# A change to a kernel

A Trainium2 kernel in Tile. Each change is traced through the code before it is run; then its result is given, and at the end why.

## The inputs

From the reference program:

~~~python
D_MODEL = 1024
BATCH = 1
SEQ = 512
DEPTH = 1
F32 = jnp.float32
EPS = 1e-6
MEM_LEN = 256
GRID_W = 64
CONV_W = 3
ML_HEADS = 4
ML_HEAD_DIM = 128
ML_WIDTH = ML_HEADS * ML_HEAD_DIM
ML_CHUNK = 64
NA_HEADS = 8
NA_HEAD_DIM = 64
NA_WIDTH = NA_HEADS * NA_HEAD_DIM
NA_WIN_ROWS_MAX = 8
NA_WIN_COLS = 16
XA_HEADS = 4
XA_HEAD_DIM = 128
XA_WIDTH = XA_HEADS * XA_HEAD_DIM
N_BRANCHES = 3
D_FF = 2816
IN_SPLITS = (ML_WIDTH, ML_WIDTH, ML_WIDTH, ML_WIDTH, 4 * ML_HEADS, 3 * NA_WIDTH, XA_WIDTH, N_BRANCHES * D_MODEL)
IN_WIDTH = sum(IN_SPLITS)
NEG_INIT = -1e30
kernel_name = "hybrid_mlstm_natten_memxattn_block"
_drawn_inputs = setup_inputs
def setup_inputs(seed: int = 0) -> dict:
    key = jax.random.key(seed)
    ks = jax.random.split(key, 24)
    def dense(k, shape, fan_in):
        return jax.random.normal(k, shape, F32) * (fan_in ** -0.5)
    def gain(k, shape):
        return 1.0 + 0.05 * jax.random.normal(k, shape, F32)
    def small(k, shape, scale):
        return scale * jax.random.normal(k, shape, F32)
    L = DEPTH
    return {
        "x": jax.random.normal(ks[0], (BATCH, SEQ, D_MODEL), F32),
        "mem": jax.random.normal(ks[1], (BATCH, MEM_LEN, D_MODEL), F32),
        "mix_norm_g": gain(ks[2], (L, D_MODEL)),
        "w_in": dense(ks[3], (L, D_MODEL, IN_WIDTH), D_MODEL),
        "b_ml_igate": small(ks[4], (L, 2, ML_HEADS), 0.1),
        "b_ml_fgate": jnp.linspace(3.0, 6.0, ML_HEADS, dtype=F32) + small(ks[5], (L, 2, ML_HEADS), 0.1),
        "w_ml_conv": dense(ks[6], (L, CONV_W, 2 * ML_WIDTH), CONV_W),
        "b_ml_conv": small(ks[7], (L, 2 * ML_WIDTH), 0.02),
        "ml_norm_g": gain(ks[8], (L, ML_WIDTH)),
        "na_rpb": small(ks[9], (L, NA_HEADS, 2 * NA_WIN_ROWS_MAX - 1, 2 * NA_WIN_COLS - 1), 0.1),
        "mem_norm_g": gain(ks[10], (L, D_MODEL)),
        "w_mem_kv": dense(ks[11], (L, D_MODEL, 2 * XA_WIDTH), D_MODEL),
        "b_merge_gate": small(ks[12], (L, N_BRANCHES * D_MODEL), 0.02),
        "w_br_ml": dense(ks[13], (L, ML_WIDTH, D_MODEL), ML_WIDTH),
        "w_br_na": dense(ks[14], (L, NA_WIDTH, D_MODEL), NA_WIDTH),
        "w_br_xa": dense(ks[15], (L, XA_WIDTH, D_MODEL), XA_WIDTH),
        "w_out": dense(ks[16], (L, D_MODEL, D_MODEL), D_MODEL),
        "ffn_norm_g": gain(ks[17], (L, D_MODEL)),
        "w_ffn_up": dense(ks[18], (L, D_MODEL, 2 * D_FF), D_MODEL),
        "w_ffn_conv": dense(ks[19], (L, CONV_W, D_FF), CONV_W),
        "b_ffn_conv": small(ks[20], (L, D_FF), 0.02),
        "w_ffn_down": dense(ks[21], (L, D_FF, D_MODEL), D_FF),
        "final_norm_g": gain(ks[22], (D_MODEL,)),
    }
def setup_inputs(seed=0):
    import zlib
    import numpy as np
    out = dict(_drawn_inputs(seed))
    spreads = {}
    factors = {'b_ml_igate': 36.913,
     'b_ml_conv': 8.0,
     'ml_norm_g': 14.486,
     'na_rpb': 26.037,
     'mem_norm_g': 8.0,
     'b_merge_gate': 8.0,
     'b_ffn_conv': 16.286,
     'ffn_norm_g': 4.592}
    for name, (base, spread) in spreads.items():
        noise = np.random.default_rng([zlib.crc32(name.encode()), seed]).standard_normal(out[name].shape)
        drawn = base * np.exp(spread * noise) if base else spread * noise
        out[name] = __import__('jax').numpy.asarray(drawn.astype(out[name].dtype))
    for name, factor in factors.items():
        out[name] = (out[name] * factor).astype(out[name].dtype)
    return out
~~~

## The kernel

This version passes the check below. Parts that the changes do not touch are left out, as marked.

~~~python
import math
from contextlib import ExitStack
import numpy as np
import concourse.bass as bass
import concourse.tile as tile
from concourse import mybir
from concourse.masks import make_identity
from concourse._compat import with_exitstack
F32 = mybir.dt.float32
F32R = mybir.dt.float32r
AF = mybir.ActivationFunctionType
ALU = mybir.AluOpType
AX = mybir.AxisListType
P = 128
S = 512
D = 1024
KT = D // P
NT = S // P
M = 256
DFF = 2816
FT = DFF // P
HF = FT // 2
HB = (HF + 1) // 2
Hf = S // 2
NU = 15
WARM = 14
RM, RB = 0.7, 1.25
RATE = 1.0
EPS = 1e-6
NEG = -1e30
BW = 1088
GAP = 16
HI256 = 48
HWD, HWT = 544, 576
UNIT = 2112
ROWS, GW = 8, 64
CW = (0, 8, 24, 32)
C_ML = (128.0 ** -0.5) / 4.0
XSC = 128.0 ** -0.5
GK = math.sqrt(2.0 / math.pi) * 0.044715
GC = 1.0 / 0.044715
TMC, TMK = (272, 512, 256), (4, 2, 4)
CUTS = ((0, 128, 256, 512, 1024), (0, 1024))
VEC = {}
# ... lines 45 to 49 left out
NVEC = _o
PRODUCTS = (("B11", "T3"), ("B21", "T2", "T1", "T4", "B22"))
QUARTERS = ("B11", "B12", "B21", "B22")
def block_list():
    L = []
    for i in range(4):
        L.append((("mlq", i), 1024))
    for f in range(4):
        L.append((("mlk", f), 1024))
    for c in range(3):
        for h in range(8 // TMK[c]):
            L.append((("tm", c, h), TMK[c] * TMC[c]))
    for n in ("xaq", "o", "memk", "memv", "naq", "nak"):
        for f in range(4):
            L.append(((n, f), 1024))
    for br in range(3):
        for fp in range(4):
            for f in (2 * fp, 2 * fp + 1) if br < 2 else range(8 if fp == 0 else 0):
                L.append((("g", br, f), 1024))
            L.append((("br", br, fp), 1024))
    for f in range(8):
        L.append((("out", f), 1024))
    for hh in range(2):
        for f in range(HF * hh, HF * (hh + 1)):
            L.append((("ua", f), 1024))
            L.append((("uu", f), 1024))
        for p in PRODUCTS[hh]:
            for i in range(HB):
                L.append((("dn", p, i), min(2, HF - 2 * i) * 512))
    return L
BLOCKS = block_list()
BINDEX = {}
# ... lines 82 to 88 left out
QSIZE = P * 512 * HF
QOFF = {}
for _n in QUARTERS:
    QOFF[_n] = _off
    _off += QSIZE
WTOTAL = _off
BCOLS = {n: (lambda k: P) for n in ("mlk", "o", "xaq", "memk", "naq", "nak", "g", "out", "ua", "uu")}
BCOLS.update({n: (lambda k: 512) for n in ("mlq", "memv", "dn")})
BCOLS["tm"] = lambda k: TMC[k[1]]
BCOLS["br"] = lambda k: 256
@with_exitstack
def hybrid_block(ctx, tc, xg, xT, memT, wflat, vecs, gbias, nabias, out):
    nc = tc.nc
    V, A, G, PE, SY = nc.vector, nc.scalar, nc.gpsimd, nc.tensor, nc.sync
    cp = ctx.enter_context(tc.tile_pool(name="cp", bufs=1))
    wp = ctx.enter_context(tc.tile_pool(name="wp", bufs=3))
    up = ctx.enter_context(tc.tile_pool(name="up", bufs=NU))
    sp = ctx.enter_context(tc.tile_pool(name="sp", bufs=7))
    tp = ctx.enter_context(tc.tile_pool(name="tp", bufs=2))
    mmp = ctx.enter_context(tc.tile_pool(name="mmp", bufs=4, space=bass.MemoryType.PSUM))
    atp = ctx.enter_context(tc.tile_pool(name="atp", bufs=4, space=bass.MemoryType.PSUM))
    dp = ctx.enter_context(tc.tile_pool(name="dp", bufs=1, space=bass.MemoryType.DRAM))
    uid = [0]
    def nm(s):
        uid[0] += 1
        return f"{s}_{uid[0]}"
    def unit(dt=F32):
        return up.tile([P, UNIT], dt, tag="unit", name=nm("u"))
    def scr(n=512):
        return sp.tile([P, S], F32, tag="scr", name=nm("s"))[:, :n]
    def tiny(n):
        return tp.tile([P, 32], F32, tag="tiny", name=nm("y"), bufs=12)[:, :n]
    def mmps():
        return mmp.tile([P, 512], F32, tag="mm", name=nm("mm"))
    def atps():
        return atp.tile([P, 512], F32, tag="at", name=nm("at"))
    wsum = {n: dp.tile([QSIZE], F32, name=f"wsum_{n}") for n in ("T1", "T2", "T3", "T4")}
    wide = lambda a: a.rearrange("(p n) -> p n", n=1024)
    quarter = lambda n: wsum[n] if n in wsum else wflat[QOFF[n]:QOFF[n] + QSIZE]
    def sum_steps():
        for d, n in (("T1", "B11"), ("T3", "B12")):
            A.dma_start(wide(wsum[d]), wide(quarter(n)))
            yield
        for d, n in (("T1", "B12"), ("T3", "B22")):
            G.dma_start(wide(wsum[d]), wide(quarter(n)), accum_op=ALU.add, max_dma_last_dim=8192)
            yield
        for d, n, m in (("T2", "T1", "B22"), ("T4", "T2", "B21")):
            G.dma_start(wide(wsum[d]), wide(quarter(n)))
            yield
            G.dma_start(wide(wsum[d]), wide(quarter(m)), accum_op=ALU.add, max_dma_last_dim=8192)
            yield
    sums = sum_steps()
    raws, split = {}, {}
    RAW_AHEAD, SPLIT_AHEAD = 3, 1
    st = {"raw": 0, "split": 0}
    def emit_raw(i):
        key, n = BLOCKS[i]
        _, off, _ = BINDEX[key]
        r = wp.tile([P, BW], F32, tag="raw", name=nm("wr"), bufs=3)
        raws[i] = r
        if i < 2:
            return [(r[:, a:b], wflat[off + P * a:off + P * b].rearrange("(p n) -> p n", p=P))
                    for a, b in zip(CUTS[i], CUTS[i][1:])]
        src = wflat
        if key[0] == "dn":
            src, off = (wsum[key[1]], off) if key[1] in wsum else (wflat, QOFF[key[1]] + off)
        SY.dma_start(r[:, :n], src[off:off + P * n].rearrange("(p n) -> p n", p=P))
    def halves(i):
        n, c = BLOCKS[i][1], BCOLS[BLOCKS[i][0][0]](BLOCKS[i][0])
        k = n // c
        k0 = k if n <= HWD else (k + 1) // 2
        return c, [(0, k0)] + ([(k0, k)] if k0 < k else [])
    def emit_split(i):
        key, n = BLOCKS[i]
        r = raws.pop(i)
        c, hs = halves(i)
        split[i] = []
        for a, b in hs:
            m = (b - a) * c
            h = wp.tile([P, HWT], F32R, tag="hi", name=nm("wh"), bufs=4)
            l = wp.tile([P, HWT], F32R, tag="lo", name=nm("wl"), bufs=4)
# ... lines 170 to 178 left out
            for k in range(a, b):
                q = slice((k - a) * c, (k - a + 1) * c)
                split[i].append((h[:, q], l[:, q]))
    def weights(key):
        i, _, n = BINDEX[key]
        while st["raw"] <= min(i + RAW_AHEAD, len(BLOCKS) - 1):
            emit_raw(st["raw"])
            st["raw"] += 1
        while st["split"] <= min(i + SPLIT_AHEAD, len(BLOCKS) - 1):
            emit_split(st["split"])
            st["split"] += 1
        return split.pop(i)
    def mm3(ps, lh, ll, rh, rl, start, stop):
        PE.matmul(ps, lh, rh, start=start, stop=False)
        PE.matmul(ps, lh, rl, start=False, stop=False)
        st["mm"] = PE.matmul(ps, ll, rh, start=False, stop=stop).ins
    def split_act(h, l, src, scale=1.0):
        A.activation(h, src, AF.Copy, scale=scale)
        V.scalar_tensor_tensor(l, src, scale, h.bitcast(F32), op0=ALU.mult, op1=ALU.subtract)
    vec = cp.tile([P, NVEC], F32, name="vec")
    gb = cp.tile([P, 16], F32, name="gbf")
    def vcol(name, i):
        o = VEC[name] + i
        return vec[:, o:o + 1]
    xk = []
    def load_x(k):
        if k < KT:
            t = scr()
            SY.dma_start(t, xT[k])
            xk.append(t)
    one = nc.const_aps.tensor(1.0, [P, 256], mybir.dt.bfloat16)
    pw = atps()
    for _ in range(WARM):
        PE.matmul(pw[:, :256], one[:, :P], one, start=True, stop=True)
    xgt = cp.tile([P, KT + S], F32, name="xgt")
# ... lines 214 to 231 left out
    A.activation(cp.tile([P, 2], F32, name="first"), nc.const_aps.tensor(1.0, [P, 2], F32), AF.Tanh)
    SY.dma_start(vec, vecs)
    cp.tile([P, GAP], F32, name="gap")
    ident = cp.tile([P, P], F32, name="ident")
    make_identity(nc, ident)
    ones = cp.tile([P, P], F32, name="ones")
    G.memset(ones, 1.0)
    onesr = cp.tile([P, P], F32R, name="onesr")
    G.memset(onesr.bitcast(F32), 1.0)
    nhalf = cp.tile([P, 16], F32, name="nhalf")
    G.memset(nhalf, -0.5)
    msk = []
    for d in range(2):
        sgn = 1 if d == 0 else -1
        m = cp.tile([P, P], F32, name=f"msk{d}")
        G.memset(m, 0.0)
        G.affine_select(out=m, in_=m, compare_op=ALU.is_ge, fill=NEG, base=0,
                        pattern=[[sgn, P]], channel_multiplier=-sgn)
        msk.append(m)
    pads = []
    for i in range(2):
        t = cp.tile([P, 514], F32, name=f"pad{i}")
# ... lines 254 to 256 left out
    mgbh = cp.tile([P, 24], F32, name="mgbh")
    V.tensor_scalar(mgbh, vec[:, VEC["mgb"]:VEC["mgb"] + 24], 0.5, None, op0=ALU.mult)
    ngh = cp.tile([P, 4], F32, name="ngh")
    V.tensor_scalar(ngh, vec[:, VEC["mlng"]:VEC["mlng"] + 4], 0.5, None, op0=ALU.mult)
    def two_parts(acc, ntok):
        h, l = [sp.tile([P, S], F32R, tag="scr", name=nm("s"))[:, :ntok] for _ in range(2)]
        A.activation(h, acc, AF.Copy)
        V.tensor_tensor(l, acc, h.bitcast(F32), op=ALU.subtract)
        return h, l
    def square_sums(parts, ntok):
        ps = atps()
        for i in range(2):
            st["mm"] = PE.matmul(ps[:, :ntok], onesr, parts[i], start=i == 0, stop=i == 1).ins
        return ps
    def rstd_cols(ps, ntok, tag, n=D):
        nt = ntok // P
        v, junk = tiny(nt), scr(P)
        for t in range(nt):
            V.tensor_tensor_reduce(junk, ps[:, t * P:(t + 1) * P], ident, 1.0 / n, 0.0, ALU.mult, ALU.add,
                                   accum_out=v[:, t:t + 1])
        col = cp.tile([P, nt], F32, name=f"rc_{tag}")
        st["pool"] = G.tensor_tensor(col, v, nhalf[:, :nt], op=ALU.pow).ins
        return col
    def rstd_wide(ps, ntok, tag, n=D):
        v, y = scr(ntok), scr(ntok)
        rb = cp.tile([P, ntok], F32, name=f"rb_{tag}", tag=f"rb{ntok}", bufs=1)
        A.activation(v, ps[:, :ntok], AF.Ln, scale=1.0 / n)
        A.activation(y, v, AF.Exp, scale=-0.5)
        V.scalar_tensor_tensor(v, ps[:, :ntok], -0.5 / n, y, op0=ALU.mult, op1=ALU.mult)
        V.tensor_tensor(v, v, y, op=ALU.mult)
        V.scalar_tensor_tensor(rb, v, 1.5, y, op0=ALU.add, op1=ALU.mult)
        return rb
    def row_parts(col, ntok):
        nt = ntok // P
        ch, cl = tp.tile([P, 32], F32R, tag="tiny", name=nm("y"), bufs=12)[:, :nt], tiny(nt)
        A.activation(ch, col, AF.Copy)
        V.tensor_tensor(cl, col, ch.bitcast(F32), op=ALU.subtract)
        dgs = []
        for c in (ch.bitcast(F32), cl):
            dg = sp.tile([P, S], F32R, tag="scr", name=nm("s"))[:, :ntok]
            for t in range(nt):
                V.tensor_scalar(dg[:, t * P:(t + 1) * P], ident, c[:, t:t + 1], None, op0=ALU.mult)
            dgs.append(dg)
        return dgs
    def rstd_row(col, ntok, tag):
        dgs = row_parts(col, ntok)
        pb = atps()
        for n, dg in enumerate(dgs):
            PE.matmul(pb[:, :ntok], onesr, dg, start=n == 0, stop=n == 1)
        rb = cp.tile([P, ntok], F32, name=f"rb_{tag}", tag=f"rb{ntok}", bufs=1)
        A.activation(rb, pb[:, :ntok], AF.Copy)
        return rb
    hx = [unit(F32R) for _ in range(4)]
    XH = [hx[k // 4 * 2][:, (k % 4) * S:(k % 4 + 1) * S] for k in range(KT)]
    XL = [hx[k // 4 * 2 + 1][:, (k % 4) * S:(k % 4 + 1) * S] for k in range(KT)]
    acc = cp.tile([P, S], F32, name="acc_x", tag="acc", bufs=1)
# ... lines 313 to 334 left out
    def x_low(h):
        V.scalar_tensor_tensor(XL[0][:, h], xk[0][:, h], xgt[:, 0:1], XH[0][:, h].bitcast(F32), op0=ALU.mult, op1=ALU.subtract)
    def x_square(k):
        if k == 0:
            A.activation(acc, xk[k], AF.Square)
        else:
            sq = scr()
            A.activation(sq, xk[k], AF.Square)
            V.scalar_tensor_tensor(acc, acc, EPS * D / P if k == 1 else 0.0, sq, op0=ALU.add, op1=ALU.add)
    norm = []
    late = []
    def flush():
        while late:
            late.pop(0)()
    def proj(key, XHs, XLs, n=S, at={}, ps=None):
        ws = weights(key)
        k0 = 0 if ps is None else 1
        if ps is None:
            ps = mmps()
        for k in range(k0, KT):
            mm3(ps[:, :n], ws[k][0], ws[k][1], XHs[k], XLs[k], k == 0, k == KT - 1)
            if k == 1:
                flush()
            if k in at:
                at[k]()
        return ps
    x_part(0)
# ... lines 362 to 396 left out
    rcc = cp.tile([P, NT], F32, name="rcc")
    V.tensor_scalar(rcc, rc, C_ML, None, op0=ALU.mult)
    npad = [0]
    def conv(ps, rbt, w, b, i, n):
        pad = pads[npad[0] % 2]
        npad[0] += 1
        V.tensor_tensor(pad[:, 1:513], ps, rbt, op=ALU.mult)
        t1 = scr()
        A.activation(t1, pad[:, 0:512], AF.Identity, scale=vcol(w, i), bias=vcol(b, i))
        V.scalar_tensor_tensor(t1, pad[:, 1:513], vcol(w, n + i), t1, op0=ALU.mult, op1=ALU.add)
        V.scalar_tensor_tensor(t1, pad[:, 2:514], vcol(w, 2 * n + i), t1, op0=ALU.mult, op1=ALU.add)
        return t1
    def silu2(dst, sl, c):
        th = scr()
        A.activation(th, c, AF.Tanh, scale=0.5)
        V.scalar_tensor_tensor(dst[:, sl], th, 1.0, c, op0=ALU.add, op1=ALU.mult)
# ... lines 413 to 419 left out
    MH = [mh_u[:, k * M:(k + 1) * M] for k in range(KT)]
    ML = [ml_u[:, k * M:(k + 1) * M] for k in range(KT)]
    macc = cp.tile([P, M], F32, name="acc_m")
    def mem_part(kp):
        t = scr()
        SY.dma_start(t.rearrange("p (k m) -> p k m", k=2), memT[:, 2 * kp:2 * kp + 2, :])
        sq = scr()
        A.activation(sq, t, AF.Square)
        for i in range(2):
            k = 2 * kp + i
            split_act(MH[k], ML[k], t[:, i * M:(i + 1) * M], vcol("mem_g", k))
            if k == 0:
                V.scalar_tensor_tensor(macc, sq[:, :M], EPS * D / P, sq[:, M:2 * M], op0=ALU.add, op1=ALU.add)
            elif k > 1:
                V.tensor_tensor(macc, macc, sq[:, i * M:(i + 1) * M], op=ALU.add)
    Gt = cp.tile([P, NT, 16], F32, name="Gt")
# ... lines 436 to 438 left out
    nav_d = dp.tile([S, 1024], F32R, name="nav_d")
    for c in range(3):
# ... lines 441 to 450 left out
        for t in range(NT):
# ... lines 452 to 458 left out
            if c > 0:
                nv = sp.tile([P, S], F32R, tag="scr", name=nm("nv"))[:, :512]
# ... lines 461 to 468 left out
    def load_vwin(hp):
        vw = unit(F32R)
        for b in range(4):
            for hf in range(2):
                i = 2 * b + hf
                for r in range(4):
                    G.dma_start(vw[r * 32:(r + 1) * 32, i * 256:(i + 1) * 256],
                                nav_v[hf, r, CW[b]:CW[b] + 32, hp * 256:(hp + 1) * 256])
        return vw
    ml = {}
    def ml_prep():
        gv = Gt.rearrange("p t (d k h) -> p t d k h", d=2, k=2)
        T4 = lambda a: a.rearrange("p (t d h) -> p t d h", t=4, d=2)
# ... lines 482 to 486 left out
        A.activation(e, af, AF.Exp, scale=-1.0)
        r = tiny(32)
        V.tensor_scalar(r, e, 2.0, None, op0=ALU.add)
        V.reciprocal(r, r)
        z = tiny(32)
        V.tensor_tensor(z, e, r, op=ALU.mult)
        z2 = tiny(32)
        V.tensor_tensor(z2, z, z, op=ALU.mult)
# ... lines 495 to 498 left out
        V.scalar_tensor_tensor(p, p, 1.0, z, op0=ALU.add, op1=ALU.mult)
        mn = tiny(32)
        V.tensor_scalar(mn, f, 0.0, None, op0=ALU.min)
        lf = cp.tile([P, 32], F32, name="lf")
        V.scalar_tensor_tensor(lf, p, -2.0, mn, op0=ALU.mult, op1=ALU.add)
        yield
        lfc = cp.tile([P, NT, 100], F32, name="lfc")
# ... lines 506 to 519 left out
        on = tp.tile([P, 2 * M], F32, tag="nab", name=nm("on"))
# ... lines 521 to 525 left out
        cu = tp.tile([P, 2 * M], F32, tag="nab", name=nm("cu"))
# ... lines 527 to 533 left out
        rd = dp.tile([2, 4, S], F32, name="rd")
# ... lines 535 to 545 left out
        em = cp.tile([P, NT, 36], F32, name="em")
        mc = cp.tile([P, NT, 36], F32, name="mc")
        A.activation(mc, pmv[:, :, 0:36], AF.Copy)
        A.activation(em, pmv[:, :, 0:36], AF.Exp, scale=-1.0)
        def spread():
# ... lines 551 to 554 left out
            tot = cp.tile([P, 4, 2, 4], F32, name="tot")
            V.tensor_copy(tot.rearrange("p t d h -> p (t d h)"), pt[:, :32])
            mh = cp.tile([P, 4, 2, 4], F32, name="mh")
            V.tensor_copy(mh.rearrange("p t d h -> p (t d h)"), pt[:, 64:96])
            V.tensor_tensor(tot, tot, mh, op=ALU.subtract)
            bi = cp.tile([P, 2, 4, 4], F32, name="bi")
            wt = cp.tile([P, 2, 4, 4], F32, name="wt")
            dec = cp.tile([P, 2, 2, 4], F32, name="dec")
# ... lines 563 to 569 left out
        ml.update(rd=rd, em=em)
        late.append(spread)
    def ml_all():
        yield from ml_prep()
        rd, em = ml["rd"], ml["em"]
        def load_R(h):
            R, rm = [], []
            for d in range(2):
                t = tp.tile([P, S], F32, tag="R", name=nm("R"), bufs=4)
                SY.dma_start(t, rd[d, h].partition_broadcast(P))
                R.append(t)
                rm.append(tp.tile([P, S], F32, tag="R", name=nm("R"), bufs=4))
            return R, rm
        def mask(R, rm):
            for d in range(2):
                with tc.issue_after(st["dve"]):
                    V.tensor_tensor(rm[d].rearrange("p (j c) -> p j c", j=4), R[d].rearrange("p (j c) -> p j c", j=4),
                                    msk[d].unsqueeze(1).to_broadcast([P, 4, P]), op=ALU.add)
        def keys(h):
# ... lines 589 to 595 left out
            C = u[:, 774:1548].rearrange("p (d c e) -> p d c e", d=2, c=3)
            def weigh():
                wt = ml["wt"]
                for d in range(2):
                    st["dve"] = V.tensor_tensor(wva[:, d], va[:, d:d + 3, h, 0:129],
                                                wt[:, d, d:d + 3, h:h + 1].to_broadcast([P, 3, 129]), op=ALU.mult).ins
# ... lines 602 to 620 left out
        def weights_J(h, J, R, rm):
# ... lines 622 to 626 left out
            E = tp.tile([P, 4, P], F32, tag="E", name=nm("E"))
# ... lines 628 to 637 left out
            return E, ps
        def values_J(h, J, E, ps, C, H, ss):
            js = slice(J * P, (J + 1) * P)
            pv = ps[:, :260].rearrange("p (d c) -> p d c", d=2)
# ... lines 642 to 654 left out
            A.activation(sq, H[:, js], AF.Square, accum_out=ss[:, J:J + 1])
        def normalise(H, ss):
            v = tiny(4)
            V.tensor_scalar(v, ss, 1.0 / 128.0, EPS, op0=ALU.mult, op1=ALU.add)
            rs = tiny(4)
            G.tensor_tensor(rs, v, nhalf[:, :4], op=ALU.pow)
            for J in range(NT):
                js = slice(J * P, (J + 1) * P)
                V.tensor_scalar(H[:, js], H[:, js], rs[:, J:J + 1], None, op0=ALU.mult)
        def emit_y(h, H):
            pt = atps()
            for J in range(NT):
                js = slice(J * P, (J + 1) * P)
                PE.transpose(pt[:, js], H[:, js], ident)
            y = scr()
            V.scalar_tensor_tensor(y, pt, ngh[:, h:h + 1], so[0][:, h * S:(h + 1) * S], op0=ALU.mult, op1=ALU.mult)
            hs = slice(h * S, (h + 1) * S)
            if not yml:
                yml.extend([unit(F32R), unit(F32R)])
            split_act(yml[0][:, hs], yml[1][:, hs], y)
        prev = None
        E = None
# ... lines 677 to 679 left out
        for h in range(4):
# ... lines 681 to 684 left out
            C = st_h[2]
            yield
            H = tp.tile([P, S], F32, tag="H", name=nm("H"), bufs=4)
            ss = tiny(4)
            mask(R, rm)
            E = weights_J(h, 0, R, rm)
            yield
            for J in range(1, NT):
# ... lines 693 to 697 left out
                E = E2
# ... lines 699 to 707 left out
    def na_all(nq, nk, vw0, yh, yl):
        QZ = [[tp.tile([P, S], F32R, tag="H", name=nm("QZ"), bufs=4) for _ in range(2)] for _ in range(2)]
# ... lines 710 to 712 left out
        def prep(hp):
            qn = nq[:, hp * S:(hp + 1) * S]
            kn = nk[:, hp * S:(hp + 1) * S]
            QL = QZ[hp % 2]
            QS, KS = [], []
            for e in range(2):
                own, oth = slice(64 * e, 64 * e + 64), slice(64 - 64 * e, 128 - 64 * e)
                q2 = tp.tile([P, S], F32R, tag="R", name=nm("QS"), bufs=4)
                k2 = tp.tile([P, S], F32R, tag="R", name=nm("KS"), bufs=4)
# ... lines 722 to 729 left out
        def bias_tile(i):
            bt = tp.tile([P, 2 * M], F32, tag="nab", name=nm("nab"))
            SY.dma_start(bt, nabias[i // 2, i % 2])
            return bt
        def scores(i, ops, bt):
            QS, KS, QL = ops
# ... lines 736 to 758 left out
        def transposes(i, sm):
# ... lines 760 to 763 left out
            for bl in range(2):
                w = tp.tile([P, 4, P], F32R, tag="E", name=nm("w")).rearrange("p a b -> p (a b)")
# ... lines 766 to 771 left out
        def values(i, pp, vw):
            e, bp = (i // 2) % 2, i % 2
            py = atps()
            for bl in range(2):
                for hf in range(2):
                    c = (2 * (2 * bp + bl) + hf) * 256 + e * P
                    PE.matmul(py[:, bl * 256:(bl + 1) * 256], vw[:, c:c + P], pp[bl][:, hf * 256:(hf + 1) * 256],
                              start=hf == 0, stop=hf == 1)
            return py
# ... lines 781 to 819 left out
    def xa_all(xq, mk, mv, yh, yl):
        rt = lambda: tp.tile([P, S], F32R, tag="R", name=nm("X"), bufs=4)
        vv = lambda a: a.rearrange("p (m c) -> p m c", m=2)
        def prep(h):
            q, k = (rt(), rt()), rt()
            split_act(q[0], q[1], xq[:, h * S:(h + 1) * S])
            k = (k[:, :M], k[:, M:])
            split_act(k[0], k[1], mk[:, h * M:(h + 1) * M])
            return q, k
        def prep_v(h):
            v = rt()
            v = (v[:, :M], v[:, M:])
            split_act(vv(v[0]), vv(v[1]), vv(mv)[:, :, h * P:(h + 1) * P])
            return v
# ... lines 834 to 852 left out
        def transposes(tq, sm, pT):
            pt = atps()
            for i in range(2):
                for hf in range(2):
                    PE.transpose(pt[:, (2 * hf + i) * P:(2 * hf + i + 1) * P],
                                 sm[:, i * M + hf * P:i * M + (hf + 1) * P], ident)
            for hf in range(2):
                ms = slice(tq * M, (tq + 1) * M)
                split_act(pT[hf][0][:, ms], pT[hf][1][:, ms], pt[:, hf * M:(hf + 1) * M])
        def values(h, v, pT):
            py = atps()
            for hf in range(2):
                vs = slice(hf * P, (hf + 1) * P)
                mm3(py, v[0][:, vs], v[1][:, vs], pT[hf][0], pT[hf][1], hf == 0, hf == 1)
            hs = slice(h * S, (h + 1) * S)
            split_act(yh[:, hs], yl[:, hs], py)
# ... lines 869 to 871 left out
        for h in range(4):
# ... lines 873 to 877 left out
            pT = [[sp.tile([P, S], F32R, tag="scr", name=nm("s"))[:, :S] for _ in range(2)] for _ in range(2)]
# ... lines 879 to 888 left out
    def step(n=1):
        quota[0] += n
        while quota[0] >= 1 and gens:
            try:
                next(gens[0])
                quota[0] -= 1
            except StopIteration:
                gens.pop(0)
        if not gens:
            quota[0] = 0.0
# ... lines 899 to 907 left out
    for f in range(4):
        ps = proj(("o", f), XH, XL)
        t = scr()
        V.tensor_tensor(t, ps, rb, op=ALU.mult)
        A.activation(t, t, AF.Tanh, scale=0.5)
        if f == 0:
            so.append(unit())
            msum = two_parts(macc, M)
        if f == 1:
            with tc.issue_after(st["mm"]):
                mps = square_sums(msum, M)
            mrb, mrc = rstd_wide(mps, M, "m"), rstd_cols(mps, M, "m")
        V.tensor_scalar(so[0][:, f * S:(f + 1) * S], t, 1.0, None, op0=ALU.add)
        if f % 2:
            next(sums)
# ... lines 923 to 925 left out
    for f in range(4):
        ps = proj(("memk", f), MH, ML, M)
        V.tensor_tensor(mk[:, f * M:(f + 1) * M], ps[:, :M], mrb, op=ALU.mult)
        if f == 1:
            next(sums)
        step(RM)
    pss = [mmps() for _ in range(2)]
    for i in range(4):
        if i == 1:
            next(sums)
        ws = weights(("memv", i))
        for t in range(2):
            tsl = slice(t * P, (t + 1) * P)
            for k in range(2):
                kk = 2 * i + k
                mm3(pss[t], MH[kk][:, tsl], ML[kk][:, tsl], ws[k][0], ws[k][1], kk == 0, kk == KT - 1)
        step(RM)
    for t in range(2):
        A.activation(mv[:, t * 512:(t + 1) * 512], pss[t], AF.Copy, scale=mrc[:, t:t + 1])
    nq, nk = unit(), unit()
    rv = lambda a: a.rearrange("p (r b c) -> p b r c", r=ROWS, b=4)
    for f in range(4):
        ps = proj(("naq", f), XH, XL)
        V.tensor_tensor(nq[:, f * S:(f + 1) * S].rearrange("p (b r c) -> p b r c", r=ROWS, b=4), rv(ps), rv(rb),
                        op=ALU.mult)
        if f % 3 == 0:
            next(sums)
        step(RB)
    for f in range(4):
        ps = proj(("nak", f), XH, XL)
        V.scalar_tensor_tensor(nk[:, f * S:(f + 1) * S], ps, 0.125, rb, op0=ALU.mult, op1=ALU.mult)
        if f % 2:
            next(sums)
        step(RB)
    mg = []
    mgv = lambda f: mg[f // 4][:, (f % 4) * S:(f % 4 + 1) * S]
    ys = {0: yml}
    tags = {0: ("ml_all",), 1: ("xa_all",), 2: ("na_all",)}
    def drain(names):
        while any(g.__name__ in names for g in gens):
            step(1)
# ... lines 967 to 975 left out
        def gate(f, t):
            ps = proj(("g", br, f), XH, XL, at={} if br else {3: lambda: step(RATE / 2)})
            V.tensor_tensor(t, ps, rb, op=ALU.mult)
            A.activation(t, t, AF.Tanh, scale=0.5, bias=mgbh[:, gi * 8 + f:gi * 8 + f + 1])
            step(1 if br else RATE / 2)
            return t
# ... lines 982 to 1007 left out
    GH = [mhu[k // 4 * 2][:, (k % 4) * S:(k % 4 + 1) * S] for k in range(KT)]
    GL = [mhu[k // 4 * 2 + 1][:, (k % 4) * S:(k % 4 + 1) * S] for k in range(KT)]
# ... lines 1010 to 1014 left out
    HH = [h2[k // 4 * 2][:, (k % 4) * S:(k % 4 + 1) * S] for k in range(KT)]
    HL = [h2[k // 4 * 2 + 1][:, (k % 4) * S:(k % 4 + 1) * S] for k in range(KT)]
    acc2 = cp.tile([P, S], F32, name="acc_2", tag="acc", bufs=1)
# ... lines 1018 to 1021 left out
        V.tensor_tensor(x2[f], ps, xr, op=ALU.add)
# ... lines 1023 to 1029 left out
    C = [unit(), unit()]
    def cv(t, f):
        o = t % 2 * D + f * S
        return C[t // 2][:, o:o + S]
    def turn(g):
        t, f = g % NT, g // NT
        pt = atps()
        for i in range(4):
            PE.transpose(pt[:, i * P:(i + 1) * P], x2[4 * f + i][:, t * P:(t + 1) * P], ident)
        A.activation(cv(t, f), pt, AF.Copy)
    pieces = [("R", 4), ("H", 4), ("nab", 2), ("E", 1)]
    r0 = [tp.tile([P, S], F32, tag=tag, name=nm("r"), **({} if n < 4 else {"bufs": 4})) for tag, k in pieces for n in [k] for _ in range(k)]
    one_, two_ = slice(0, Hf), slice(Hf, S)
    def parts():
        us = [unit(F32R) for _ in range(3)]
        at = lambda i: us[i // 8][:, i % 8 * Hf:(i % 8 + 1) * Hf]
        return [at(2 * k) for k in range(HF)], [at(2 * k + 1) for k in range(HF)]
    def product(name, ab, banks, first, hold=0, then={}):
        ah, al = ab
        ws = []
        for i in range(HB):
            ws += weights(("dn", name, i))
            if i == 0:
                flush()
            for g in then.get(i, ()):
                g()
            for k in range(2 * i, len(ws)):
                for t in range(2):
                    if k < HF - hold or t == 0:
                        tile_mm(ah[k], al[k], ws[k], banks[t], t, first and k == 0)
        for k in range(HF - hold, HF):
            tile_mm(ah[k], al[k], ws[k], banks[1], 1, first and k == 0)
    def tile_mm(ah, al, w, bank, t, start):
        ts = slice(t * P, (t + 1) * P)
        PE.matmul(bank, ah[:, ts], w[0], start=start, stop=False, skip_group_check=True)
        PE.matmul(bank, ah[:, ts], w[1], start=False, stop=False, skip_group_check=True)
        PE.matmul(bank, al[:, ts], w[0], start=False, stop=True, skip_group_check=True)
    def gather(banks, a, f, op):
        for t in range(2):
            c = cv(2 * a + t, f)
            V.tensor_tensor(c, c, banks[t], op=op)
    ss = [tiny(2) for _ in range(NT)]
    def squares(t, f):
        sq = scr()
        A.activation(sq, cv(t, f), AF.Square, scale=D ** -0.5, accum_out=ss[t][:, f:f + 1])
    def gain(t, f):
        G.tensor_tensor(cv(t, f), cv(t, f), gfin[:, f * S:(f + 1) * S], op=ALU.mult)
    def finish(t):
        col = tiny(1)
        v = tiny(1)
        V.tensor_scalar(v, ss[t][:, 0:1], EPS, ss[t][:, 1:2], op0=ALU.add, op1=ALU.add)
        G.tensor_tensor(col, v, nhalf[:, :1], op=ALU.pow)
        for f in range(2):
            A.activation(cv(t, f), cv(t, f), AF.Copy, scale=col)
        SY.dma_start(out[t * P:(t + 1) * P, :], C[t // 2][:, t % 2 * D:(t % 2 + 1) * D])
    for hh in range(2):
        if hh == 0:
            a11, s3 = parts(), parts()
        else:
            ru = [unit() for _ in range(3)]
            r1 = [ru[j // 4][:, j % 4 * S:(j % 4 + 1) * S] for j in range(HF)]
            a12, s1 = parts(), parts()
        for j in range(HF):
            f = HF * hh + j
            if f == 0:
                wa, wu = weights(("ua", f)), weights(("uu", f))
                pa, pu = mmps(), mmps()
                for k in range(KT):
# ... lines 1098 to 1107 left out
            else:
                pa = pa1 if f == 1 else proj(("ua", f), HH, HL)
                if 2 <= f < 10:
                    turn(f - 2)
            c = conv(pa, rb2, "ffw", "ffb", f, FT)
            sq = scr()
            A.activation(sq, c, AF.Square)
            V.scalar_tensor_tensor(sq, sq, GC, c, op0=ALU.add, op1=ALU.mult)
            A.activation(sq, sq, AF.Tanh, scale=GK)
            V.scalar_tensor_tensor(c, sq, 1.0, c, op0=ALU.add, op1=ALU.mult)
            G.tensor_tensor(c, c, rb2, op=ALU.mult)
            if f > 0:
                pu = pu1 if f == 1 else proj(("uu", f), HH, HL)
            r = (r1 if hh else r0)[j]
            V.tensor_tensor(r, pu, c, op=ALU.mult)
            if hh == 0:
                split_act(a11[0][j], a11[1][j], r[:, one_], 0.5)
                G.tensor_tensor(r[:, one_], r[:, one_], r[:, two_], op=ALU.subtract)
                late.append(lambda j=j, r=r: split_act(s3[0][j], s3[1][j], r[:, one_], 0.5))
            else:
                q = r0[j]
                split_act(a12[0][j], a12[1][j], r[:, one_], 0.5)
                G.tensor_tensor(q[:, two_], q[:, two_], r[:, two_], op=ALU.subtract)
                late.append(lambda j=j, q=q: split_act(s1[0][j], s1[1][j], q[:, two_], 0.5))
                G.tensor_tensor(q[:, one_], q[:, one_], r[:, two_], op=ALU.add)
                G.tensor_tensor(r[:, one_], r[:, one_], q[:, one_], op=ALU.subtract)
        if hh == 0:
            pa_, pd = [atps() for _ in range(2)], [mmps() for _ in range(2)]
            product("B11", a11, pa_, True)
            product("T3", s3, pd, True, then={0: [lambda: gather(pa_, 0, 0, ALU.add)]})
            late.append(lambda b=pd: (gather(b, 1, 0, ALU.add), gather(b, 1, 1, ALU.subtract)))
    pd, pc = [mmps() for _ in range(2)], [atps() for _ in range(2)]
    s2, gfin = parts(), unit()
    SY.dma_start(gfin[:, :D], gbias[16:].partition_broadcast(P))
    def slices(ab, src, cols, scale, i0=0):
        d = {}
        for j in range(HF):
            d.setdefault(min(i0 + j // 2, HB - 1), []).append(lambda j=j: split_act(ab[0][j], ab[1][j], src[j][:, cols], scale))
        return d
    def ready(f, *ts):
        for t in ts:
            squares(t, f)
            gain(t, f)
    def at(d, i, *fs):
        d.setdefault(i, []).extend(fs)
        return d
    product("B21", a12, pd, True, then=slices(s2, r0, one_, -0.5))
    a22 = parts()
    product("T2", s2, pa_, False, then=at(slices(a22, r1, two_, 0.5, 1), 1, lambda: gather(pd, 0, 0, ALU.add),
                                          lambda: ready(0, 0, 1)))
    s4 = parts()
    product("T1", s1, pc, True, then=at(slices(s4, r1, one_, 0.5, 1), 0, lambda: gather(pa_, 0, 1, ALU.subtract),
                                        lambda: gather(pa_, 1, 1, ALU.subtract)))
    product("T4", a22, pa_, False, then={0: [lambda: gather(pc, 1, 1, ALU.add), lambda: ready(1, 2, 3)]})
    product("B22", s4, pc, False, hold=3, then={0: [lambda: gather(pa_, 1, 0, ALU.add), lambda: ready(0, 2, 3),
                                                    lambda: finish(2), lambda: finish(3)]})
    for t in range(2):
        V.tensor_tensor(cv(t, 1), cv(t, 1), pc[t], op=ALU.add)
        if t == 0:
            squares(0, 1)
            gain(0, 1)
            finish(0)
    s0 = tiny(1)
    V.tensor_scalar(s0, ss[1][:, 0:1], EPS, None, op0=ALU.add)
    squares(1, 1)
    col = tiny(1)
    v = tiny(1)
    V.tensor_tensor(v, s0, ss[1][:, 1:2], op=ALU.add)
    G.tensor_tensor(col, v, nhalf[:, :1], op=ALU.pow)
    oa, ob = scr(), scr()
    A.activation(oa[:, :256], cv(1, 0)[:, :256], AF.Copy, scale=col)
    V.tensor_scalar(oa[:, 256:], cv(1, 0)[:, 256:], col, None, op0=ALU.mult)
    SY.dma_start(out[P:2 * P, :512], oa)
    V.scalar_tensor_tensor(ob[:, :256], cv(1, 1)[:, :256], col, gfin[:, S:S + 256], op0=ALU.mult, op1=ALU.mult)
    V.scalar_tensor_tensor(ob[:, 256:], cv(1, 1)[:, 256:], col, gfin[:, S + 256:D], op0=ALU.mult, op1=ALU.mult)
    A.dma_start(out[P:2 * P, 512:], ob)
def _tiles(a):
    return a.reshape(-1, P, a.shape[1]).transpose(1, 0, 2)
# ... lines 1186 to 1200 left out
    for key, n in BLOCKS:
# ... lines 1202 to 1241 left out
    wflat = np.concatenate(parts)
# ... lines 1243 to 1257 left out
        cols = CW[b] + kc
# ... lines 1259 to 1268 left out
def kernel(**inputs):
    import concourse.bacc as _bacc
    from concourse.bass_utils import run_bass_kernel_spmd as _run
    inp = {k: np.asarray(v) for k, v in inputs.items()}
    arrays = {k: np.ascontiguousarray(v) for k, v in _layout(inp).items()}
    nc = _bacc.Bacc("TRN2", target_bir_lowering=False, num_devices=1, dynamic_dma_scratch_size=8192)
    args = {k: nc.dram_tensor(k, v.shape, mybir.dt.from_np(v.dtype), kind="ExternalInput").ap() for k, v in arrays.items()}
    out = nc.dram_tensor("out", (S, D), F32, kind="ExternalOutput").ap()
    with tile.TileContext(nc) as tc:
        hybrid_block(tc, out=out, **args)
    r = _run(nc, [arrays], core_ids=[0])
    return r.results[0]["out"].reshape(1, S, D)
~~~

## The check

Each version is built for the chip and then run in the instruction-level simulator with its race detector on. The run must end, and the outputs must be finite and agree with the reference within bounds. A version can fail by a data race, a semaphore race, a deadlock, NaN or inf, wrong values, a read of memory that it has not written, or a refusal by the build. The simulator fills memory that was never written with NaN and refuses most reads of bytes that still belong to an earlier tile. Tile gives a tile its slot at its first write; tiles of one tag take their slots in the order in which the code first writes them, while other ready work may be reordered; a deadlock over slots is found when the kernel is built.

## Change 1, to the kernel above

~~~diff
--- before.py
+++ after.py
@@ -48,6 +48,7 @@
     VEC[_n] = _o
     _o += _w
 NVEC = _o
+SUMS = {"xaq": 0.5, "o": 0.5, "memk": 0.5, "naq": 0.5, "nak": 0.5, ("g", 0): 0.5, "out": 0.5, "ua": 0.5}
 PRODUCTS = (("B11", "T3"), ("B21", "T2", "T1", "T4", "B22"))
 QUARTERS = ("B11", "B12", "B21", "B22")
 def block_list():
@@ -87,6 +88,7 @@
     BINDEX[_k] = (_i, _off, _n)
     _off += P * _n
 QSIZE = P * 512 * HF
+QCUT = (0, P * 512 * 4, P * 512 * 8, QSIZE)
 QOFF = {}
 for _n in QUARTERS:
     QOFF[_n] = _off
@@ -122,22 +124,32 @@
         return mmp.tile([P, 512], F32, tag="mm", name=nm("mm"))
     def atps():
         return atp.tile([P, 512], F32, tag="at", name=nm("at"))
-    wsum = {n: dp.tile([QSIZE], F32, name=f"wsum_{n}") for n in ("T1", "T2", "T3", "T4")}
+    wsum = {(n, c): dp.tile([QCUT[c + 1] - QCUT[c]], F32, name=f"wsum_{n}_{c}") for n in PRODUCTS[0][1:] + PRODUCTS[1][1:4] for c in range(3)}
     wide = lambda a: a.rearrange("(p n) -> p n", n=1024)
-    quarter = lambda n: wsum[n] if n in wsum else wflat[QOFF[n]:QOFF[n] + QSIZE]
+    def quarter(n, c):
+        return wide(wsum[n, c] if (n, c) in wsum else wflat[QOFF[n] + QCUT[c]:QOFF[n] + QCUT[c + 1]])
     def sum_steps():
-        for d, n in (("T1", "B11"), ("T3", "B12")):
-            A.dma_start(wide(wsum[d]), wide(quarter(n)))
-            yield
-        for d, n in (("T1", "B12"), ("T3", "B22")):
-            G.dma_start(wide(wsum[d]), wide(quarter(n)), accum_op=ALU.add, max_dma_last_dim=8192)
-            yield
-        for d, n, m in (("T2", "T1", "B22"), ("T4", "T2", "B21")):
-            G.dma_start(wide(wsum[d]), wide(quarter(n)))
-            yield
-            G.dma_start(wide(wsum[d]), wide(quarter(m)), accum_op=ALU.add, max_dma_last_dim=8192)
-            yield
+        for d, n, m in (("T3", "B12", "B22"), ("T1", "B11", "B12"), ("T2", "T1", "B22"), ("T4", "T2", "B21")):
+            for i in range(6):
+                after = yield
+                c = i % 3
+                mark = G.tensor_copy(tiny(1), after[:, 0:1].bitcast(F32)).ins
+                with tc.issue_after(mark):
+                    if i < 3:
+                        G.dma_start(quarter(d, c), quarter(n, c))
+                    else:
+                        G.dma_start(quarter(d, c), quarter(m, c), accum_op=ALU.add, max_dma_last_dim=8192)
     sums = sum_steps()
+    next(sums)
+    nsum = [0.0]
+    def sum_step(rate, ws):
+        nsum[0] += rate
+        if nsum[0] >= 1:
+            nsum[0] -= 1
+            try:
+                sums.send(ws[0][1])
+            except StopIteration:
+                pass
     raws, split = {}, {}
     RAW_AHEAD, SPLIT_AHEAD = 3, 1
     st = {"raw": 0, "split": 0}
@@ -151,7 +163,8 @@
                     for a, b in zip(CUTS[i], CUTS[i][1:])]
         src = wflat
         if key[0] == "dn":
-            src, off = (wsum[key[1]], off) if key[1] in wsum else (wflat, QOFF[key[1]] + off)
+            c = key[2] // 2
+            src, off = (wsum[key[1], c], off - QCUT[c]) if (key[1], c) in wsum else (wflat, QOFF[key[1]] + off)
         SY.dma_start(r[:, :n], src[off:off + P * n].rearrange("(p n) -> p n", p=P))
     def halves(i):
         n, c = BLOCKS[i][1], BCOLS[BLOCKS[i][0][0]](BLOCKS[i][0])
@@ -348,6 +361,8 @@
             late.pop(0)()
     def proj(key, XHs, XLs, n=S, at={}, ps=None):
         ws = weights(key)
+        if (key[0], key[1]) in SUMS or key[0] in SUMS:
+            sum_step(SUMS.get(key[0]) or SUMS[key[:2]], ws)
         k0 = 0 if ps is None else 1
         if ps is None:
             ps = mmps()
@@ -918,21 +933,15 @@
                 mps = square_sums(msum, M)
             mrb, mrc = rstd_wide(mps, M, "m"), rstd_cols(mps, M, "m")
         V.tensor_scalar(so[0][:, f * S:(f + 1) * S], t, 1.0, None, op0=ALU.add)
-        if f % 2:
-            next(sums)
         step(RB)
     mkv = unit()
     mk, mv = mkv[:, 0:1024], mkv[:, 1024:2048]
     for f in range(4):
         ps = proj(("memk", f), MH, ML, M)
         V.tensor_tensor(mk[:, f * M:(f + 1) * M], ps[:, :M], mrb, op=ALU.mult)
-        if f == 1:
-            next(sums)
         step(RM)
     pss = [mmps() for _ in range(2)]
     for i in range(4):
-        if i == 1:
-            next(sums)
         ws = weights(("memv", i))
         for t in range(2):
             tsl = slice(t * P, (t + 1) * P)
@@ -948,14 +957,10 @@
         ps = proj(("naq", f), XH, XL)
         V.tensor_tensor(nq[:, f * S:(f + 1) * S].rearrange("p (b r c) -> p b r c", r=ROWS, b=4), rv(ps), rv(rb),
                         op=ALU.mult)
-        if f % 3 == 0:
-            next(sums)
         step(RB)
     for f in range(4):
         ps = proj(("nak", f), XH, XL)
         V.scalar_tensor_tensor(nk[:, f * S:(f + 1) * S], ps, 0.125, rb, op0=ALU.mult, op1=ALU.mult)
-        if f % 2:
-            next(sums)
         step(RB)
     mg = []
     mgv = lambda f: mg[f // 4][:, (f % 4) * S:(f % 4 + 1) * S]
@@ -1068,20 +1073,42 @@
         for t in range(2):
             c = cv(2 * a + t, f)
             V.tensor_tensor(c, c, banks[t], op=op)
-    ss = [tiny(2) for _ in range(NT)]
-    def squares(t, f):
+    sv = cp.tile([P, 3 * NT], F32, name="sv")
+    ss = [sv[:, 2 * t:2 * t + 2] for t in range(NT)]
+    def squares(src, t, f):
         sq = scr()
-        A.activation(sq, cv(t, f), AF.Square, scale=D ** -0.5, accum_out=ss[t][:, f:f + 1])
+        A.activation(sq, src, AF.Square, scale=D ** -0.5, accum_out=ss[t][:, f:f + 1])
     def gain(t, f):
         G.tensor_tensor(cv(t, f), cv(t, f), gfin[:, f * S:(f + 1) * S], op=ALU.mult)
-    def finish(t):
+    def ready(f, *ts):
+        for t in ts:
+            squares(cv(t, f), t, f)
+            gain(t, f)
+    def early(t, f):
+        v = sv[:, 2 * NT + t:2 * NT + t + 1]
+        V.tensor_scalar(v, ss[t][:, f:f + 1], EPS, None, op0=ALU.add)
+        return v
+    def power(t, v, f):
         col = tiny(1)
-        v = tiny(1)
-        V.tensor_scalar(v, ss[t][:, 0:1], EPS, ss[t][:, 1:2], op0=ALU.add, op1=ALU.add)
-        G.tensor_tensor(col, v, nhalf[:, :1], op=ALU.pow)
-        for f in range(2):
-            A.activation(cv(t, f), cv(t, f), AF.Copy, scale=col)
+        V.tensor_tensor(col, ss[t][:, f:f + 1], v, op=ALU.add)
+        G.tensor_tensor(col, col, nhalf[:, :1], op=ALU.pow)
+        return col
+    def finish(t, v):
+        col = power(t, v, 0)
+        A.activation(cv(t, 0), cv(t, 0), AF.Copy, scale=col)
+        V.tensor_scalar(cv(t, 1), cv(t, 1), col, None, op0=ALU.mult)
         SY.dma_start(out[t * P:(t + 1) * P, :], C[t // 2][:, t % 2 * D:(t % 2 + 1) * D])
+    def split_half(ab, j, src, eng=V):
+        A.activation(ab[0][j], src, AF.Copy)
+        eng.tensor_tensor(ab[1][j], src, ab[0][j].bitcast(F32), op=ALU.subtract)
+    def slices(ab, src, cols, i0, eng=V):
+        d = {}
+        for j in range(HF):
+            d.setdefault(min(i0 + j // 2, HB - 1), []).append(lambda j=j: split_half(ab, j, src[j][:, cols], eng))
+        return d
+    def also(d, i, *fs):
+        d.setdefault(i, []).extend(fs)
+        return d
     for hh in range(2):
         if hh == 0:
             a11, s3 = parts(), parts()
@@ -1115,72 +1142,61 @@
             V.scalar_tensor_tensor(sq, sq, GC, c, op0=ALU.add, op1=ALU.mult)
             A.activation(sq, sq, AF.Tanh, scale=GK)
             V.scalar_tensor_tensor(c, sq, 1.0, c, op0=ALU.add, op1=ALU.mult)
-            G.tensor_tensor(c, c, rb2, op=ALU.mult)
+            (V if j == HF - 1 else G).tensor_tensor(c, c, rb2, op=ALU.mult)
             if f > 0:
                 pu = pu1 if f == 1 else proj(("uu", f), HH, HL)
-            r = (r1 if hh else r0)[j]
-            V.tensor_tensor(r, pu, c, op=ALU.mult)
-            if hh == 0:
-                split_act(a11[0][j], a11[1][j], r[:, one_], 0.5)
-                G.tensor_tensor(r[:, one_], r[:, one_], r[:, two_], op=ALU.subtract)
-                late.append(lambda j=j, r=r: split_act(s3[0][j], s3[1][j], r[:, one_], 0.5))
-            else:
-                q = r0[j]
-                split_act(a12[0][j], a12[1][j], r[:, one_], 0.5)
-                G.tensor_tensor(q[:, two_], q[:, two_], r[:, two_], op=ALU.subtract)
-                late.append(lambda j=j, q=q: split_act(s1[0][j], s1[1][j], q[:, two_], 0.5))
-                G.tensor_tensor(q[:, one_], q[:, one_], r[:, two_], op=ALU.add)
-                G.tensor_tensor(r[:, one_], r[:, one_], q[:, one_], op=ALU.subtract)
+            def gated(j=j, pu=pu, c=c):
+                r, q = (r1 if hh else r0)[j], r0[j]
+                V.scalar_tensor_tensor(r, pu, 0.5, c, op0=ALU.mult, op1=ALU.mult)
+                if hh == 0:
+                    split_half(a11, j, r[:, one_])
+                    G.tensor_tensor(r[:, one_], r[:, two_], r[:, one_], op=ALU.subtract)
+                    late.append(lambda: split_half(s3, j, r[:, one_]))
+                else:
+                    split_half(a12, j, r[:, one_])
+                    G.tensor_tensor(q[:, two_], q[:, two_], r[:, two_], op=ALU.subtract)
+                    late.append(lambda: split_half(s1, j, q[:, two_]))
+                    G.tensor_tensor(q[:, one_], q[:, one_], r[:, two_], op=ALU.subtract)
+                    G.tensor_tensor(r[:, one_], r[:, one_], q[:, one_], op=ALU.add)
+            if j < HF - 1:
+                gated()
         if hh == 0:
             pa_, pd = [atps() for _ in range(2)], [mmps() for _ in range(2)]
-            product("B11", a11, pa_, True)
-            product("T3", s3, pd, True, then={0: [lambda: gather(pa_, 0, 0, ALU.add)]})
-            late.append(lambda b=pd: (gather(b, 1, 0, ALU.add), gather(b, 1, 1, ALU.subtract)))
+            product("B11", a11, pa_, True, then={1: [gated]})
+            product("T3", s3, pd, True, then={1: [lambda: gather(pa_, 0, 0, ALU.add)]})
+            late.append(lambda b=pd: (gather(b, 1, 0, ALU.subtract), gather(b, 1, 1, ALU.add)))
     pd, pc = [mmps() for _ in range(2)], [atps() for _ in range(2)]
     s2, gfin = parts(), unit()
     SY.dma_start(gfin[:, :D], gbias[16:].partition_broadcast(P))
-    def slices(ab, src, cols, scale, i0=0):
-        d = {}
-        for j in range(HF):
-            d.setdefault(min(i0 + j // 2, HB - 1), []).append(lambda j=j: split_act(ab[0][j], ab[1][j], src[j][:, cols], scale))
-        return d
-    def ready(f, *ts):
-        for t in ts:
-            squares(t, f)
-            gain(t, f)
-    def at(d, i, *fs):
-        d.setdefault(i, []).extend(fs)
-        return d
-    product("B21", a12, pd, True, then=slices(s2, r0, one_, -0.5))
+    product("B21", a12, pd, True, then=also(slices(s2, r0, one_, 1), 1, gated))
     a22 = parts()
-    product("T2", s2, pa_, False, then=at(slices(a22, r1, two_, 0.5, 1), 1, lambda: gather(pd, 0, 0, ALU.add),
-                                          lambda: ready(0, 0, 1)))
+    product("T2", s2, pa_, False, then=also(slices(a22, r1, two_, 1, G), 1, lambda: gather(pd, 0, 0, ALU.add),
+                                            lambda: ready(0, 0, 1)))
     s4 = parts()
-    product("T1", s1, pc, True, then=at(slices(s4, r1, one_, 0.5, 1), 0, lambda: gather(pa_, 0, 1, ALU.subtract),
-                                        lambda: gather(pa_, 1, 1, ALU.subtract)))
-    product("T4", a22, pa_, False, then={0: [lambda: gather(pc, 1, 1, ALU.add), lambda: ready(1, 2, 3)]})
-    product("B22", s4, pc, False, hold=3, then={0: [lambda: gather(pa_, 1, 0, ALU.add), lambda: ready(0, 2, 3),
-                                                    lambda: finish(2), lambda: finish(3)]})
-    for t in range(2):
-        V.tensor_tensor(cv(t, 1), cv(t, 1), pc[t], op=ALU.add)
-        if t == 0:
-            squares(0, 1)
-            gain(0, 1)
-            finish(0)
-    s0 = tiny(1)
-    V.tensor_scalar(s0, ss[1][:, 0:1], EPS, None, op0=ALU.add)
-    squares(1, 1)
-    col = tiny(1)
-    v = tiny(1)
-    V.tensor_tensor(v, s0, ss[1][:, 1:2], op=ALU.add)
-    G.tensor_tensor(col, v, nhalf[:, :1], op=ALU.pow)
+    product("T1", s1, pc, True, then=also(slices(s4, r1, one_, 1, G), 1, lambda: gather(pa_, 0, 1, ALU.subtract),
+                                          lambda: gather(pa_, 1, 1, ALU.subtract)))
+    product("T4", a22, pa_, False, then={1: [lambda: gather(pc, 1, 1, ALU.add), lambda: ready(1, 2, 3)]})
+    vs = {}
+    def last_residual():
+        PE.matmul(pc[1], ident, cv(1, 1), start=False, stop=False, skip_group_check=True)
+    product("B22", s4, pc, False, hold=5, then={
+        1: [lambda: gather(pa_, 1, 0, ALU.add), lambda: ready(0, 2, 3)],
+        2: [lambda: vs.update({t: early(t, t < 2 and 0 or 1) for t in range(NT)})],
+        3: [last_residual, lambda: finish(2, vs[2])],
+        4: [lambda: finish(3, vs[3])]})
+    V.tensor_tensor(cv(0, 1), cv(0, 1), pc[0], op=ALU.add)
+    squares(cv(0, 1), 0, 1)
+    col = power(0, vs[0], 1)
+    V.tensor_scalar(cv(0, 0), cv(0, 0), col, None, op0=ALU.mult)
+    V.scalar_tensor_tensor(cv(0, 1), cv(0, 1), col, gfin[:, S:D], op0=ALU.mult, op1=ALU.mult)
+    SY.dma_start(out[:P, :], C[0][:, :D])
+    squares(pc[1], 1, 1)
+    col = power(1, vs[1], 1)
     oa, ob = scr(), scr()
-    A.activation(oa[:, :256], cv(1, 0)[:, :256], AF.Copy, scale=col)
-    V.tensor_scalar(oa[:, 256:], cv(1, 0)[:, 256:], col, None, op0=ALU.mult)
-    SY.dma_start(out[P:2 * P, :512], oa)
-    V.scalar_tensor_tensor(ob[:, :256], cv(1, 1)[:, :256], col, gfin[:, S:S + 256], op0=ALU.mult, op1=ALU.mult)
-    V.scalar_tensor_tensor(ob[:, 256:], cv(1, 1)[:, 256:], col, gfin[:, S + 256:D], op0=ALU.mult, op1=ALU.mult)
-    A.dma_start(out[P:2 * P, 512:], ob)
+    A.activation(oa, cv(1, 0), AF.Copy, scale=col)
+    A.dma_start(out[P:2 * P, :S], oa)
+    V.scalar_tensor_tensor(ob, pc[1], col, gfin[:, S:D], op0=ALU.mult, op1=ALU.mult)
+    SY.dma_start(out[P:2 * P, S:], ob)
 def _tiles(a):
     return a.reshape(-1, P, a.shape[1]).transpose(1, 0, 2)
 def _layout(inp):
~~~

### Trace

1. The hunks in order.
- `SUMS` and `QCUT` add constants.
- `wsum` becomes 12 DRAM tiles keyed `(n, c)`. `sum_steps` issues 24 GpSimd DMAs, each behind a `mark` copy from a `lo` tile into a `tiny` tile.
- `emit_raw` picks chunk `key[2] // 2`.
- `proj` calls `sum_step`, and the old `next(sums)` calls go.
- `ss` moves into a new `cp` tile `sv` [128, 12]. `early`, `power`, `finish`, `split_half`, `slices` and `also` are new or rewritten.
- `gated` folds in the factor 0.5, flips signs, and is deferred for j = 10.
- The `then` hooks move, `hold` becomes 5, and `last_residual` adds a matmul into `pc[1]`. The tail reads `pc[1]` directly.

2. Do the chunks match the readers? HF = 11 and HB = 6. `QCUT` is 0, 128·2048, 128·4096 and 128·5632 elements. The chunks have 256, 256 and 192 rows of 1024. Blocks i = 0..4 have 1024 columns and i = 5 has 512. Taking `off` = 128·1024·i inside the quarter (the `BINDEX` lines are partly left out), i = 0 and 1 fill chunk 0. Block 3 starts at 128·1024 inside chunk 1. Block 5 starts at 128·1024 inside chunk 2 and ends at 128·1536, the size of that chunk. The keys are T3, T2, T1 and T4, as needed.

3. Are all 24 DMAs issued before their readers? `next(sums)` stops at the first `yield`, and each `send` issues one DMA. The 24th raises `StopIteration` after its DMA, and the `except` catches it. For `("g", 0, f)`, `SUMS.get("g")` is None and `SUMS[key[:2]]` gives 0.5. The printed calls are o 4, memk 4, naq 4, nak 4, g0 8 and ua f = 2..21, which is 20. That makes 44 calls and 22 sends. The `xaq` and `out` projections are left out; with their 12 calls the total is 28 sends, and four calls of either suffice. T3 needs sends 1 to 6, which are done by call 12, long before its blocks load. T4 is read only after the last `ua`. Each copy, accumulate and later read goes through the `wsum[n, c]` tile, so Tile orders them by semaphore and not by queue position.

4. Can `mark` deadlock? It reads `ws[0][1]`, which `emit_split` has already traced, and it writes a `tiny` tile with no reader. It waits only on earlier code, and later `tiny` first writes wait only behind it. The source is SBUF, which GpSimd can read. There is no cycle here.

5. Signs, with r now halved. Call the halves A11, A21 (r0) and A12, A22 (r1).
- `s3` was A11 − A21 and is now A21 − A11. The gathers swap to `subtract` for (1,0) and `add` for (1,1), which compensates.
- `s1` = A21 − A22 in both versions.
- `q[:, one_]` was A11 − A21 + A22, split with −0.5. It is now A21 − A11 − A22, split unscaled, which gives the same `s2`.
- `r[:, one_]` was A12 minus the old q and is now A12 plus the new q, which gives the same `s4`.

6. Deferred `gated`, j = 10. For hh = 0 it runs at i = 1 of B11, and `a11[·][10]` is first read at i = 5. Its late `s3` split is flushed at i = 0 of T3. For hh = 1 it runs at i = 1 of B21. `slices(s2, r0, one_, 1)` puts j = 0, 1 at i = 1 and j = 8, 9, 10 at `min(…, 5)` = 5, which is after `gated` updates `r0[10]`. The late `s1` split is flushed at i = 0 of T2, one product before T1. The name `hh` still holds the right value at both calls. `pu` holds one `mm` bank beside the two of `pd`, which is 3 of 4. The `unit` tag peaks at C 2, h2 4, ru 3, a12 3 and s1 3, which is 15 = NU. The four h2 slots free after the last `uu` matmul, which does not depend on `gated`, and they serve `gfin` and `s2`.

7. `last_residual`. T1 set the written-bits of `pc[1]` with `start` at k = 0, and no later `start` touches that bank. The Trainium skill, "PSUM — Partial Sum Buffer", states that a matmul without the first flag adds where the bit is set, so `cv(1, 1)` is added. `gather(pc, 1, 1, ALU.add)` read the bank in T4, before this write. `cv(1, 1)` already holds its turn and the T1-time subtract, and it has no gain yet. With `hold=5`, k = 6..10 for t = 1 follow after the loop. Both operands are F32 in SBUF and N = 512. The later ScalarE and VectorE reads of `pc[1]` are in one tile, which Tile serializes.

8. New operand: `eng=G` writes the F32R `ab[1][j]` with `tensor_tensor`. Both inputs are SBUF. Whether GpSimd may write float32r, the Trainium skill does not say, so this stays open. `sv` holds 48 bytes per partition, and the SBUF total cannot be formed because several tiles are left out.

9. Who writes `sv` before `early` reads it? `ss[t][:, f]` is column 2t + f.
- `ready(0, 0, 1)` in T2 writes columns 0 and 2.
- `ready(1, 2, 3)` in T4 writes columns 5 and 7.
- `ready(0, 2, 3)` at i = 1 of B22 writes columns 4 and 6.
- Columns 1 and 3 are first written after B22, by `squares(cv(0, 1), 0, 1)` and `squares(pc[1], 1, 1)`.

At i = 2 the hook calls `early(t, t < 2 and 0 or 1)`. For t = 2 and 3, `False or 1` gives 1, so columns 5 and 7 are read, and `power(t, v, 0)` adds columns 4 and 6 correctly. Does t = 0 get f = 0? `True and 0` is 0, and `0 or 1` is 1, so f = 1 for every t. Then `V.tensor_scalar(v, ss[t][:, f:f + 1], EPS, None, op0=ALU.add)` reads column 1 for t = 0 and column 3 for t = 1. Nothing has written them at that point in the code, and Tile places the later squares after this read on every schedule.

10. What those bytes hold. `sv` is its own tile in `cp`, a pool with `bufs=1` that stays open for the whole kernel. No earlier tile owned the slot, so the refusal for stale bytes does not apply and the columns hold the NaN fill. Columns 8 and 9 become NaN. `power(0, vs[0], 1)` gives a NaN `col`, which scales `cv(0, 0)` and `cv(0, 1)` and reaches `out[:P, :]`. `power(1, vs[1], 1)` does the same to `oa` and `ob`. Rows 0 to 255 of the output are NaN. With finite contents they would still be wrong, since columns 0 and 2 never enter the sum.

11. Weighing. The F32R write on GpSimd and the SBUF total would be met first, at build, but neither is shown to fail by a printed line. The read of columns 1 and 3 is certain on every schedule. It could be reported as a read of unwritten memory, but the slot has no earlier owner and the fill is NaN. The forecast is that the build succeeds and the run produces NaN in `early` and then in the first 256 output rows.

Verdict before the run: it produces NaN or inf (chance of passing: 2 in 100).

### Result

The version read memory that it had not written, or went out of bounds.

~~~text
RuntimeError: Attempt to read data for sbuf tensor sv_5544 (id: 924) accessed memory that's uninitialized
~~~

## Trying a fix

Step 9 found it: `t < 2 and 0 or 1` is 1 for every t, so `early` reads columns 1 and 3 of the message's `sv_5544` before `squares` writes them. The repair must pass 0 for t = 0, 1 and 1 for t = 2, 3, the columns that `power` does not add later.

~~~diff
--- before.py
+++ after.py
@@ -1182,5 +1182,5 @@
     product("B22", s4, pc, False, hold=5, then={
         1: [lambda: gather(pa_, 1, 0, ALU.add), lambda: ready(0, 2, 3)],
-        2: [lambda: vs.update({t: early(t, t < 2 and 0 or 1) for t in range(NT)})],
+        2: [lambda: vs.update({t: early(t, 0 if t < 2 else 1) for t in range(NT)})],
         3: [last_residual, lambda: finish(2, vs[2])],
         4: [lambda: finish(3, vs[3])]})
~~~

`early` now reads columns 0, 2, 5 and 7, all written by `ready` before i = 2 of B22, and `power` adds columns 1, 3, 4 and 6. Each sum is complete and no allocation changes. The build already passed with the F32R writes on GpSimd. What remains is a second fault in the tail or in the values that the abort hid; the recount of signs, banks and order in the trace makes that unlikely. Chance of passing: 88 in 100.

The patched version passed the check.

The run confirms that `0 if t < 2 else 1` cures the fault: the whole check passed, and no later fault in the tail showed. It was not run on a chip. The patch adds no order and gives up no part of the change. The printed lines show no other `and`/`or` selector to mend. One run of the whole version does not prove the sign flips, `hold=5` or the float32r writes by GpSimd one by one.

## Why change 1 failed

The deciding rule comes from the message: the simulator refuses a VectorE read of unwritten SBUF bytes at the read itself, before any NaN can spread. That the slot had no earlier owner does not exempt the read.

In the kernel before the change, order protected these lines: `finish(0)` came after `squares(0, 1)`, and `s0` read only `ss[1][:, 0:1]`, which `ready(0, 0, 1)` had already written.

A chip would be harmed too (not run): rows 0 to 255 would be scaled from leftover bytes, with columns 0 and 2 missing from the sums.

The trace in hindsight. The trace found the cause in step 9 but forecast the wrong failure. Step 10 is false in "Columns 8 and 9 become NaN", in the NaN `col` of `power` that follows from it, and in "Rows 0 to 255 of the output are NaN": the read of `sv` was refused and the run stopped there. The forecast of step 11 that the run produces NaN is false for the same reason. Step 11 named that refusal as possible and set it aside because the slot had no earlier owner. Steps 2 and 3 rested partly on left-out lines (`BINDEX`, the `xaq` and `out` calls). The build accepted the F32R write by `eng=G` and the SBUF total, and the patched version keeps both; that settles nothing about the chip. The trace named no second fault, and the patched version showed none.

To carry over. When a change picks a column of a partly filled tile by a computed index, evaluate the expression for every loop value (`x and 0 or 1` is always 1) and list which columns are written before that read. A read of an unwritten column of `sv` was refused at the read, not carried on as NaN.
